# A change to a kernel

A Trainium2 kernel in Tile. Each change is traced through the code before it is run; then its result is given, and at the end why.

## The inputs

From the reference program:

~~~python
D_MODEL = 1024
BATCH = 1
SEQ = 1024
DEPTH = 2
GRID_W = 64
CTX_LEN = 256
NORM_EPS = 1e-6
NA_HEADS = 4
NA_HEAD_DIM = 64
NA_ROWS = 8
NA_COLS = 16
NA_QCOLS = 16
NA_KCOLS = NA_QCOLS + NA_COLS
NA_WIDTH = NA_HEADS * NA_HEAD_DIM
DF_HEADS = 4
DF_HEAD_DIM = 32
DF_WIDTH = DF_HEADS * 2 * DF_HEAD_DIM
DF_Q_BLOCK = 128
ROPE_BASE = 10000.0
SSM_HEADS = 8
SSM_HEAD_DIM = 64
SSM_D_INNER = SSM_HEADS * SSM_HEAD_DIM
SSM_GROUPS = 2
SSM_STATE = 128
SSM_CONV = 5
SSM_CHUNK = 128
SSM_CONV_DIM = SSM_D_INNER + 2 * SSM_GROUPS * SSM_STATE
D_MIX = NA_WIDTH + DF_WIDTH + SSM_D_INNER
IN_SPLITS = (NA_WIDTH, NA_WIDTH, NA_WIDTH, DF_WIDTH, DF_WIDTH, DF_WIDTH, SSM_D_INNER, SSM_CONV_DIM, 2 * SSM_HEADS)
IN_COLS = sum(IN_SPLITS)
D_FF = 2816
FFN_CONV = 3
kernel_name = 'hymba_style_na_diff_ssd_block'
~~~

The reference program's inputs, by name, type and shape:

~~~text
x: float32 [1, 1024, 1024]
c: float32 [1, 1024]
ctx: float32 [1, 256, 1024]
c_ctx: float32 [1024]
w_ada: float32 [2, 1024, 6144]
b_ada: float32 [2, 6144]
g_mix: float32 [2, 1024]
g_ffn: float32 [2, 1024]
w_in: float32 [2, 1024, 3088]
na_q_gain: float32 [2, 64]
na_k_gain: float32 [2, 64]
na_rpb: float32 [2, 4, 15, 31]
df_q_gain: float32 [2, 32]
df_k_gain: float32 [2, 32]
df_lambda: float32 [2, 4, 32]
df_subln: float32 [2, 64]
ssm_conv_w: float32 [2, 5, 1024]
ssm_conv_b: float32 [2, 1024]
ssm_dt_bias: float32 [2, 2, 8]
ssm_a_log: float32 [2, 2, 8]
ssm_d: float32 [2, 8]
ssm_norm: float32 [2, 512]
w_out: float32 [2, 1024, 1024]
ffn_w_up: float32 [2, 1024, 5632]
ffn_conv_w: float32 [2, 3, 2816]
ffn_conv_b: float32 [2, 2816]
ffn_w_down: float32 [2, 2816, 1024]
~~~

## The kernel

This version passes the check below. Parts that the changes do not touch are left out, as marked.

~~~python
from contextlib import ExitStack, contextmanager
import math
import numpy as np
import concourse.bass as bass
import concourse.tile as tile
from concourse import mybir
from concourse._compat import with_exitstack
F32 = mybir.dt.float32
F32R = mybir.dt.float32r
ACTF = mybir.ActivationFunctionType
ALU = mybir.AluOpType
AX = mybir.AxisListType
PSUM = bass.MemoryType.PSUM
DRAM = bass.MemoryType.DRAM
D = 1024
KT = 8
SEQ = 1024
CTX = 256
T = SEQ + CTX
NL = 2
GRID_W = 64
EPS = 1e-6
NF = 22
# ... lines 24 to 29 stand in the diff
V_CW = 0
V_CB = V_CW + 40
V_FW = V_CB + 8
V_FB = V_FW + 66
V_NAQ = V_FB + 22
V_NAK = V_NAQ + 1
V_DFQ = V_NAK + 1
V_DFK = V_DFQ + 1
V_SUB = V_DFK + 1
# ... lines 39 to 65 left out
def hybrid_kernel(ctx, tc, xin, cc, w_ada, bada, gmf, w_in, w_dt, w_out, w_up, w_dn, vec, cst, rope, nab, out):
    nc = tc.nc
    V, S, G, PE, SP = nc.vector, nc.scalar, nc.gpsimd, nc.tensor, nc.sync
    const = ctx.enter_context(tc.tile_pool(name="const", bufs=1))
# ... lines 70 to 91 left out
    w_p = ctx.enter_context(tc.tile_pool(name="w", bufs=3))
    mm_p = ctx.enter_context(tc.tile_pool(name="mm", bufs=3, space=PSUM))
    ps_p = ctx.enter_context(tc.tile_pool(name="ps", bufs=1, space=PSUM))
    dr = ctx.enter_context(tc.tile_pool(name="dr", bufs=1, space=DRAM))
    @contextmanager
    def prio(off):
        p0 = tc.cur_priority
        tc.cur_priority = p0 + off
        yield
        tc.cur_priority -= off
    def at_prio(gen, off):
        while True:
            with prio(off):
                if next(gen, "end") == "end":
                    return
            yield
    def phase(name, side="left"):
        return tc.tile_pool(name=name, bufs=1, side=side, reuse_waits="tile")
    bg = [iter(())]
    bg_rate = [1.0]
    bg_due = [0.0]
    def bg_step():
        bg_due[0] += bg_rate[0]
        while bg_due[0] >= 1.0:
            bg_due[0] -= 1.0
            next(bg[0], None)
    def bg_finish():
        for _ in bg[0]:
            pass
    cs = const.tile([128, NCST], F32, name="cs")
    SP.dma_start(out=cs, in_=cst)
    vc = const.tile([128, NL, NV], F32, name="vc")
    SP.dma_start(out=vc, in_=vec)
    ccs = const.tile([128, KT, 2], F32, name="ccs")
    SP.dma_start(out=ccs, in_=cc)
    bad = const.tile([128, NL, 48], F32, name="bad")
    SP.dma_start(out=bad, in_=bada)
    gm = const.tile([128, NL, 2, KT], F32, name="gm")
    SP.dma_start(out=gm, in_=gmf)
# ... lines 131 to 137 left out
    sil = ccs
    act(out=sil, in_=ccs, func=ACTF.Silu)
    sil4 = const.tile([128, KT, 4], F32R, name="sil4")
    V.tensor_copy(out=sil4[:, :, 0:2], in_=sil)
    V.tensor_tensor(out=sil4[:, :, 2:4], in0=sil, in1=sil4[:, :, 0:2].bitcast(F32), op=ALU.subtract)
    mods = [const.tile([128, 6, KT, 2], F32, name=f"mods{l}") for l in range(NL)]
    amod = [const.tile([128, 2, KT, 2], F32, name=f"amod{l}") for l in range(NL)]
    ALLC = [(0, 512), (512, 512), (1024, 256)]
    MAINC = ALLC[:2]
    hH = [[None] * 3 for _ in range(KT)]
    hL = [[None] * 3 for _ in range(KT)]
    hp = [None, None]
    def open_h(nm):
        hp[0] = ExitStack()
        hp[1] = hp[0].enter_context(tc.tile_pool(name=nm, bufs=1, side="right", reuse_waits="tile"))
    def close_h():
        hp[0].close()
    def new_h(ci=None):
        h_p = hp[1]
        for i, (_, n) in enumerate(ALLC):
            if ci is None or ci == i:
                for k in range(KT):
                    hH[k][i] = h_p.tile([128, n], F32R, tag=f"hH{k}_{i}", name=f"hH{k}_{i}")
                    hL[k][i] = h_p.tile([128, n], F32R, tag=f"hL{k}_{i}", name=f"hL{k}_{i}")
    def hsl(hx, k, t0, n):
        ci = t0 // 512
        o = t0 - ALLC[ci][0]
        return hx[k][ci][:, o:o + n]
    def load_raw(src, pool=None):
        w = (pool or w_p).tile([128, 1024], F32, tag="wr", name="wr", bufs=6 if pool else 2)
        SP.dma_start(out=w, in_=src)
        return w
    def load_w(src, eng=None):
        wr = load_raw(src)
# ... lines 172 to 176 left out
    def mmt(n=512):
        return mm_p.tile([128, 512], F32, tag="mm", name="mm")
    def pst(tag, bufs):
        return ps_p.tile([128, 512], F32, tag=tag, name=tag, bufs=bufs)
    def split(out_h, out_l, src, eng=None):
        S.copy(out=out_h, in_=src)
        (eng or V).tensor_tensor(out=out_l, in0=src, in1=out_h.bitcast(F32), op=ALU.subtract)
    def ada_half(l, s, e, split_w, pool=None):
        pa = pst("o", 1)
        nr = 4 if split_w else 2
        for j in range(4):
            src = w_ada[l, j * 256:(j + 1) * 256, s * 1024 + e * 512:s * 1024 + (e + 1) * 512] \
                .rearrange("(k p) c -> p k c", k=2)
            if split_w:
                ws = load_w(src, V)
            else:
                ws = (load_raw(src, pool),)
            for i, w in enumerate(ws):
                for kk in range(2):
                    k = 2 * j + kk
                    st = sil4[:, k] if split_w else sil[:, k]
                    PE.matmul(pa[0:nr, :], st, w[:, kk * 512:(kk + 1) * 512],
# ... lines 199 to 220 stand in the diff
            for e in range(2):
# ... lines 222 to 241 stand in the diff
        for _ in range(n):
            next(side[0], None)
    def side_finish():
        for _ in side[0]:
            pass
    def norm_temps(pool):
        tl = lambda nm, n=512: pool.tile([128, n], F32, name=nm)
        return dict(acc=[tl(f"acc{i}", n) for i, (_, n) in enumerate(ALLC)], sq=[tl("sq0"), tl("sq1")],
                    rv=tl("rv"), nt=[tl(f"nt{i}") for i in range(4)])
    def norm_sq(tmp, ci, k, xv):
        n = ALLC[ci][1]
        acc = tmp["acc"][ci][:, :n]
        if k == 0:
            act(out=acc, in_=xv, func=ACTF.Square)
        else:
            sq = tmp["sq"][k % 2][:, :n]
            act(out=sq, in_=xv, func=ACTF.Square)
            V.tensor_tensor(out=acc, in0=acc, in1=sq, op=ALU.add)
    def norm_apply(tmp, l, i, xt, ci):
        c0, n = ALLC[ci]
        w = 1 if c0 >= SEQ else 0
        acc = tmp["acc"][ci][:, :n]
        pm = pst("t", 2)
        PE.matmul(pm[:, :n], C(C_ONE), acc, start=True, stop=True)
        rs = acc
        rstd(rs, pm[:, :n], 1.0 / D, tmp["rv"][:, :n], tmp["sq"][0][:, :n])
        new_h(ci)
        for k in range(KT):
            t = tmp["nt"][k % len(tmp["nt"])][:, :n]
            V.tensor_tensor(out=t, in0=xt[k][:, c0:c0 + n], in1=rs, op=ALU.mult)
            act(out=t, in_=t, func=ACTF.Identity,
                scale=amod[l][:, i, k, w:w + 1], bias=mods[l][:, 3 * i, k, w:w + 1])
            oh, ol = hH[k][ci], hL[k][ci]
            V.tensor_copy(out=oh, in_=t)
            (G if k % 2 else V).tensor_tensor(out=ol, in0=t, in1=oh.bitcast(F32), op=ALU.subtract)
    def rstd(out, ps, scale, v, t=None):
# ... lines 278 to 286 left out
        V.scalar_tensor_tensor(out=out, in0=v, scalar=1.5, in1=out, op0=ALU.add, op1=ALU.mult)
    def proj_chunk(wh, wl, c0, n, evac):
        ps = mmt()
        for k in range(KT):
            ks = slice(k * 128, (k + 1) * 128)
            r = hsl(hH, k, c0, n)
            PE.matmul(ps[:, :n], wh[:, ks], r, start=(k == 0), stop=False)
            PE.matmul(ps[:, :n], wh[:, ks], hsl(hL, k, c0, n), start=False, stop=False)
            PE.matmul(ps[:, :n], wl[:, ks], r, start=False, stop=(k == KT - 1))
        evac(ps[:, :n], c0, n)
        bg_step()
    def proj(src, chunks, evac):
        wh, wl = load_w(src)
        for c0, n in chunks:
            proj_chunk(wh, wl, c0, n, evac)
    def proj_many(srcs, chunks, evacs):
        ws = [load_w(x) for x in srcs]
        for c0, n in chunks:
            for (wh, wl), ev in zip(ws, evacs):
                proj_chunk(wh, wl, c0, n, ev)
    def proj_tm(src2, tiles, evac):
        w2 = [load_w(s) for s in src2]
        for t in tiles:
            ps = mmt()
            for k in range(KT):
                wh, wl = w2[k // 4]
                ks = slice((k % 4) * 256, (k % 4 + 1) * 256)
                th, tl = hsl(hH, k, t * 128, 128), hsl(hL, k, t * 128, 128)
                PE.matmul(ps[:, :256], th, wh[:, ks], start=(k == 0), stop=False)
                PE.matmul(ps[:, :256], th, wl[:, ks], start=False, stop=False)
                PE.matmul(ps[:, :256], tl, wh[:, ks], start=False, stop=(k == KT - 1))
            evac(ps[:, :256], t)
            bg_step()
    ud = [dr.tile([8, 128, T], F32, name=f"ud{l}") for l in range(NL)]
    zd = [dr.tile([4, 128, T], F32, name=f"zd{l}") for l in range(NL)]
    qkd = [dr.tile([2, 2, 2, 128, T], F32, name=f"qkd{l}") for l in range(NL)]
    nqd = [dr.tile([2, 2, 2, 128, T], F32, name=f"nqd{l}") for l in range(NL)]
    nvd = [dr.tile([T, 256], F32, name=f"nvd{l}") for l in range(NL)]
    ydd = [dr.tile([8, 2, 128, T], F32, name=f"ydd{l}") for l in range(NL)]
    xtd = [dr.tile([10, 128, 512], F32, name=f"xtd{l}") for l in range(NL)]
    std = [dr.tile([10, 128, 512], F32, name=f"std{l}") for l in range(NL)]
    pvd = [dr.tile([2, 10, 128, 512], F32, name=f"pvd{l}") for l in range(NL)]
    xd = dr.tile([KT, 128, SEQ], F32, name="xd")
    def dfproj(l, dfv, qchunks, lam, gq, gnq, sub, lam_init):
        NT = 10
        with phase(f"dp_{l}", "right") as p:
# ... lines 333 to 339 left out
            V.tensor_reduce(out=ls, in_=lp, axis=AX.X, op=ALU.add)
# ... lines 341 to 343 left out
            V.tensor_scalar(out=lam, in0=lam, scalar1=lam_init, scalar2=None, op0=ALU.add)
# ... lines 345 to 347 left out
            def dfqk(iq, b):
                gain = gq if iq == 0 else vcol(l, V_DFK)
                def ev(ps, c0, n):
                    tl = lambda nm, bufs=2, dt=F32: p.tile([128, 512], dt, tag=nm, name=nm, bufs=bufs)[:, :n]
                    oh, ol = tl("qoh", 2, F32R), tl("qol", 2, F32R)
                    qs, sq, rs, qn = tl("qs"), ol.bitcast(F32), tl("qrs"), tl("qn")
                    act(out=sq, in_=ps, func=ACTF.Square)
                    pm = pst("t", 2)[:, :n]
                    PE.matmul(pm, C(C_BD32), sq, start=True, stop=True)
                    rstd(rs, pm, 1.0 / 32, oh.bitcast(F32), sq)
                    V.scalar_tensor_tensor(out=qn, in0=ps, scalar=gain, in1=rs, op0=ALU.mult, op1=ALU.mult)
                    if c0 < SEQ:
                        pr = pst("t", 2)[:, :n]
                        PE.matmul(pr, C(C_ROPE), qn, start=True, stop=True)
                        G.tensor_tensor(out=qn, in0=qn, in1=rp[:, 0, c0:c0 + n], op=ALU.mult)
                        V.tensor_tensor(out=qs, in0=pr, in1=rp[:, 1, c0:c0 + n], op=ALU.mult)
                        V.tensor_tensor(out=qn, in0=qn, in1=qs, op=ALU.add)
                    split(oh, ol, qn)
                    SP.dma_start(out=qkd[l][iq, b, 0, :, c0:c0 + n], in_=oh.bitcast(F32))
                    SP.dma_start(out=qkd[l][iq, b, 1, :, c0:c0 + n], in_=ol.bitcast(F32))
# ... lines 368 to 374 left out
    def mixer(l):
        full = l == 0
        qchunks = ALLC if full else MAINC
        NT = 10
        ph = ExitStack()
        keep = ph.enter_context(phase(f"keep{l}"))
        dts = keep.tile([128, NT, 16], F32, name="dts")
        la = keep.tile([128, NT, 16], F32, name="la")
        ecs = keep.tile([128, NT, 16], F32, name="ecs")
# ... lines 384 to 388 left out
        with phase(f"m1_{l}") as p:
            pads = []
            for i in range(2):
# ... lines 392 to 394 left out
                pads.append(pd)
            def xbc_ev(b):
                pd = pads[b % 2]
                def ev(ps, c0, n):
                    o = 2 + c0 if c0 < SEQ else 1030
                    S.copy(out=pd[:, o:o + n], in_=ps)
                return ev
            def xbc_conv(b):
# ... lines 403 to 405 left out
                V.tensor_scalar(out=a, in0=pd[:, 0:1284], scalar1=vcol(l, cw), scalar2=vcol(l, V_CB + b),
                                op0=ALU.mult, op1=ALU.add)
                for j in range(1, 5):
                    V.scalar_tensor_tensor(out=a, in0=pd[:, j:j + 1284], scalar=vcol(l, cw + j), in1=a,
                                           op0=ALU.mult, op1=ALU.add)
                act(out=a, in_=a, func=ACTF.Silu)
                SP.dma_start(out=ud[l][b, :, 0:SEQ], in_=a[:, 0:SEQ])
                SP.dma_start(out=ud[l][b, :, SEQ:T], in_=a[:, 1028:1284])
            MARK(nc, f'xbc{l}')
            proj_many([w_in[l, B_XBC + b] for b in range(2)], ALLC, [xbc_ev(b) for b in range(2)])
# ... lines 416 to 420 left out
            for b in range(2, 8):
                proj(w_in[l, B_XBC + b], ALLC, xbc_ev(b))
# ... lines 423 to 425 left out
        da = ExitStack()
        dfv = da.enter_context(phase(f"dfv{l}")).tile([128, NT, 256], F32, name="dfv")
        with phase(f"sw{l}") as sp:
          dte = sp.tile([128, NT, 16], F32, name="dte")
          tot = sp.tile([128, NT, 16], F32, name="tot")
          with phase(f"dtp{l}") as p:
            MARK(nc, f'dt{l}')
            wdr = p.tile([128, KT, 16], F32, name="wdr")
            SP.dma_start(out=wdr, in_=w_dt[l].rearrange("p (k c) -> p k c", k=KT))
            wdt = p.tile([128, KT, 32], F32R, name="wdt")
            V.tensor_copy(out=wdt[:, :, 0:16], in_=wdr)
            V.tensor_tensor(out=wdt[:, :, 16:32], in0=wdr, in1=wdt[:, :, 0:16].bitcast(F32), op=ALU.subtract)
            dt32 = p.tile([32, T], F32, name="dt32")
            for c0, n in ALLC:
                ps = mmt()
                for k in range(KT):
                    PE.matmul(ps[0:32, :n], wdt[:, k], hsl(hH, k, c0, n), start=(k == 0), stop=False)
                    PE.matmul(ps[0:32, :n], wdt[:, k], hsl(hL, k, c0, n), start=False, stop=(k == KT - 1))
                V.tensor_copy(out=dt32[:, c0:c0 + n], in_=ps[0:32, :n])
            pd_ = pst("t", 2)
            for t in range(NT):
                PE.matmul(pd_[:, t * 16:(t + 1) * 16], dt32[:, t * 128:(t + 1) * 128], C(C_I16, 16, 32),
                          start=True, stop=True)
            sm = lambda nm: p.tile([128, NT, 16], F32, name=nm)
            x0, ax, e, u, lu, um, eq = [sm(nm) for nm in ("sx", "sax", "se", "su", "slu", "sum_", "seq")]
            V.tensor_tensor(out=x0, in0=pd_[:, 0:160].rearrange("p (t c) -> p t c", t=NT),
                            in1=vc[:, l, V_DTB:V_DTB + 16].unsqueeze(1).to_broadcast([128, NT, 16]), op=ALU.add)
# ... lines 453 to 455 left out
            V.tensor_scalar(out=u, in0=e, scalar1=1.0, scalar2=None, op0=ALU.add)
            act(out=lu, in_=u, func=ACTF.Ln)
            V.tensor_scalar(out=um, in0=u, scalar1=-1.0, scalar2=None, op0=ALU.add)
            V.tensor_scalar(out=eq, in0=um, scalar1=0.0, scalar2=None, op0=ALU.is_equal)
            V.tensor_tensor(out=um, in0=um, in1=eq, op=ALU.add)
            V.reciprocal(out=um, in_=um)
            V.tensor_tensor(out=lu, in0=lu, in1=um, op=ALU.mult)
            V.tensor_tensor(out=lu, in0=lu, in1=eq, op=ALU.add)
            V.tensor_tensor(out=lu, in0=lu, in1=e, op=ALU.mult)
            V.scalar_tensor_tensor(out=dts, in0=x0, scalar=0.0, in1=lu, op0=ALU.max, op1=ALU.add)
            ea = p.tile([128, 16], F32, name="ea")
            act(out=ea, in_=vc[:, l, V_ALOG:V_ALOG + 16], func=ACTF.Exp)
            V.scalar_tensor_tensor(out=la, in0=dts, scalar=-1.0, in1=ea.unsqueeze(1).to_broadcast([128, NT, 16]),
                                   op0=ALU.mult, op1=ALU.mult)
            lam2 = la.rearrange("p t c -> p (t c)")
            for dst, mf, mb in ((dte, C_SE, C_PE), (ecs, C_PI, C_SI), (tot, C_ONE, None)):
                pm = pst("t", 2)
                PE.matmul(pm[:, 0:160], C(mf), lam2, start=True, stop=True)
                v = pm[:, 0:160].rearrange("p (t c) -> p t c", t=NT)
                if mb is None:
                    act(out=dst, in_=v, func=ACTF.Exp)
                else:
                    act(out=dst[:, :, 0:8], in_=v[:, :, 0:8], func=ACTF.Exp)
                    pm2 = pst("t", 2)
                    PE.matmul(pm2[:, 0:160], C(mb), lam2, start=True, stop=True)
                    v2 = pm2[:, 0:160].rearrange("p (t c) -> p t c", t=NT)
                    act(out=dst[:, :, 8:16], in_=v2[:, :, 8:16], func=ACTF.Exp)
            V.tensor_tensor(out=dte, in0=dte, in1=dts, op=ALU.mult)
          if True:
            p = sp
            MARK(nc, f'sweep{l}')
            ssd_states(l, p, dte, tot, full)
            MARK(nc, f'z{l}')
            silu_tables()
            def zblk(b):
                def ev(ps, c0, n):
                    z = p.tile([128, 512], F32, tag="z", name="z", bufs=2)
                    act(out=z[:, :n], in_=ps, func=ACTF.Silu)
                    SP.dma_start(out=zd[l][b, :, c0:c0 + n], in_=z[:, :n])
                proj(w_in[l, B_Z + b], qchunks, ev)
            for b in range(4):
                zblk(b)
                side_step(3)
# ... lines 499 to 507 stand in the diff
            gain = gnq if iq == 0 else vcol(l, V_NAK)
            def ev(ps, c0, n):
                tl = lambda nm, dt=F32, bufs=2: np_.tile([128, 512], dt, tag=nm, name=nm, bufs=bufs)[:, :n]
                qs, ol = tl("aqs"), tl("aqsq", F32R)
                sq = ol.bitcast(F32)
                act(out=sq, in_=ps, func=ACTF.Square)
                pm = pst("t", 2)[:, :n]
                PE.matmul(pm, C(C_BD64), sq, start=True, stop=True)
                oh = tl("aoh", F32R)
                rstd(sq, pm, 1.0 / 64, oh.bitcast(F32))
                V.scalar_tensor_tensor(out=qs, in0=ps, scalar=gain, in1=sq, op0=ALU.mult, op1=ALU.mult)
                if iq == 0 and c0 < SEQ:
                    ohv = oh.rearrange("p (j r c) -> p r j c", j=4, r=8)
                    olv = ol.rearrange("p (j r c) -> p r j c", j=4, r=8)
                    qv = qs.rearrange("p (r j c) -> p r j c", j=4, r=8)
                else:
                    ohv, olv, qv = oh, ol, qs
                S.copy(out=ohv, in_=qv)
                G.tensor_tensor(out=olv, in0=qv, in1=ohv.bitcast(F32), op=ALU.subtract)
                SP.dma_start(out=nqd[l][iq, b, 0, :, c0:c0 + n], in_=oh.bitcast(F32))
                SP.dma_start(out=nqd[l][iq, b, 1, :, c0:c0 + n], in_=ol.bitcast(F32))
            proj(w_in[l, (B_NAQ, B_NAK)[iq] + b], ALLC if iq else qchunks, ev)
        MARK(nc, f'naproj{l}')
        for b in range(2):
# ... lines 532 to 539 stand in the diff
        def df_stream():
            ks = {}
            units = [(b, qt, hh) for b in range(2) for qt in range(10 if full else 8) for hh in range(2)]
            held = {}
# ... lines 544 to 550 stand in the diff
                ks[b] = t
            def load_q(b, qt):
                t = p.tile([128, 4, 128], F32R, tag="qst", name="qst", bufs=2)
                for j in range(4):
                    SP.dma_start(out=t[32 * j:32 * j + 32].bitcast(F32),
                                 in_=qkd[l][0, b, j % 2, :, qt * 128:qt * 128 + 128]
                                 .rearrange("(m d) t -> d m t", m=4))
                qst[b, qt] = t
            def keys(qt):
                k0, nk = (0, T) if qt < 8 else (SEQ, CTX)
                return k0, nk, [(c, min(512, nk - c)) for c in range(0, nk, 512)]
            def scores(b, qt, hh):
                if b not in ks:
                    load_k(b)
                if (b, qt) not in qst:
                    load_q(b, qt)
                k0, nk, kch = keys(qt)
                es = []
                sums = p.tile([128, 2], F32, tag="sums", name="sums", bufs=4)
                for m in range(2):
                    mi = hh * 2 + m
# ... lines 572 to 578 stand in the diff
                    nm = p.tile([128, 1], F32, tag="nm", name="nm", bufs=4)
                    V.tensor_reduce(out=nm, in_=mx[:, 0:len(kch)], axis=AX.X, op=ALU.max, negate=True)
                    act(out=e[:, 0:nk], in_=e[:, 0:nk], func=ACTF.Exp, bias=nm, accum_out=sums[:, m:m + 1])
                    es.append(e)
                V.reciprocal(out=sums, in_=sums)
                r1 = p.tile([128, 1], F32, tag="r1", name="r1", bufs=4)
                V.tensor_tensor(out=r1, in0=sums[:, 1:2], in1=lam, op=ALU.mult)
                G.tensor_scalar(out=es[1][:, 0:nk], in0=es[1][:, 0:nk], scalar1=r1, scalar2=1.0,
                                op0=ALU.mult, op1=ALU.mult)
                V.scalar_tensor_tensor(out=es[0][:, 0:nk], in0=es[0][:, 0:nk], scalar=sums[:, 0:1],
                                       in1=es[1][:, 0:nk], op0=ALU.mult, op1=ALU.subtract)
                held[b, qt, hh] = es[0]
            def turn(b, qt, hh):
                k0, nk, kch = keys(qt)
                e0 = held[b, qt, hh]
                ac = []
                for c, n in kch:
                    at = p.tile([128, n], F32, tag=f"at{n}", name="at", bufs=n // 128)
                    tp = pst("t", 2)
                    for i in range(n // 128):
                        PE.transpose(tp[:, i * 128:(i + 1) * 128], e0[:, c + i * 128:c + (i + 1) * 128], ident)
                    S.copy(out=at[:, :n], in_=tp[:, :n])
                    ac.append(at)
                held[b, qt, hh] = ac
            def values(b, qt):
                g0, gn = (qt // 4 * 4, 4) if qt < 8 else (8, 2)
                qi = qt - g0
                if qi == 0:
                    po[b] = pst("o", 1)
                k0, nk, kch = keys(qt)
                nkt = nk // 128
                for kt in range(nkt):
                    for hh in range(2):
                        hd = 2 * b + hh
                        PE.matmul(po[b][64 * hh:64 * hh + 64, qi * 128:(qi + 1) * 128],
                                  dfv[:, k0 // 128 + kt, hd * 64:(hd + 1) * 64],
# ... lines 615 to 624 left out
                pm = pst("t", 2)[:, :n]
                PE.matmul(pm, C(C_BD64), sq, start=True, stop=True)
                rstd(sq, pm, 1.0 / 64, oh.bitcast(F32))
                V.scalar_tensor_tensor(out=sq, in0=pv, scalar=sub, in1=sq, op0=ALU.mult, op1=ALU.mult)
                split(oh, sq, sq, G)
                SP.dma_start(out=ydd[l][2 + b, 0, :, c0:c0 + n], in_=oh.bitcast(F32))
                SP.dma_start(out=ydd[l][2 + b, 1, :, c0:c0 + n], in_=sq)
            for i in range(len(units) + 1):
                if i < len(units):
                    scores(*units[i])
                if i > 0:
                    b, qt, hh = units[i - 1]
                    turn(b, qt, hh)
# ... lines 638 to 645 stand in the diff
            nv = nv_p.tile([128, 256], F32, tag="nv", name="nv", bufs=2)
            S.copy(out=nv, in_=ps)
            SP.dma_start(out=nvd[l][t * 128:(t + 1) * 128, :], in_=nv)
        proj_tm([w_in[l, B_NAV], w_in[l, B_NAV + 1]], range(NT), evn)
        bg[0] = iter(())
        nvx.close()
# ... lines 652 to 672 stand in the diff
        return a.rearrange("p (h d) -> p h d", h=8)
    def bc8(a, c, d):
        return a[:, c, 8 * d:8 * d + 8].unsqueeze(2).to_broadcast([128, 8, 64])
    def ssd_states(l, p, dte, tot, full):
        order = [8, 9] + list(range(8))
        prev = None
        for i, c in enumerate(order):
            ux = p.tile([128, 6, 128], F32, tag="ux", name="ux", bufs=2)
            SP.dma_start(out=ux, in_=ud[l][0:6, :, c * 128:(c + 1) * 128].rearrange("b p t -> p b t"))
            xt = p.tile([128, 512], F32, tag="xt", name="xt", bufs=2)
            bt = p.tile([128, 256], F32, tag="bt", name="bt", bufs=2)
            tp = pst("t", 2)
            for j in range(4):
                PE.transpose(tp[:, j * 128:(j + 1) * 128], ux[:, j], ident)
            S.copy(out=xt, in_=tp)
            if c < 8 or full:
                SP.dma_start(out=xtd[l][c], in_=xt)
            tp = pst("t", 2)
            for j in range(2):
                PE.transpose(tp[:, j * 128:(j + 1) * 128], ux[:, 4 + j], ident)
            S.copy(out=bt, in_=tp[:, 0:256])
            for d in range(2):
# ... lines 695 to 697 left out
                G.tensor_tensor(out=v8(xw), in0=v8(xt), in1=bc8(dte, c, d), op=ALU.mult)
                st = pst("s", 2)
                for g in range(2):
                    PE.matmul(st[:, g * 256:(g + 1) * 256], bt[:, g * 128:(g + 1) * 128],
# ... lines 702 to 706 left out
                else:
                    nxt = p.tile([128, 512], F32, tag="pf", name="pf", bufs=2)
                    if prev is None:
                        V.tensor_copy(out=nxt, in_=st)
                    else:
                        V.tensor_tensor(out=v8(nxt), in0=v8(prev), in1=bc8(tot, c, 0), op=ALU.mult)
                        V.tensor_tensor(out=nxt, in0=nxt, in1=st, op=ALU.add)
                    prev = nxt
                    if order[i + 1] < 8 or full:
                        SP.dma_start(out=pvd[l][0, order[i + 1]], in_=nxt)
        prev = None
        for c in range(9, 0, -1):
            sb = p.tile([128, 512], F32, tag="sb", name="sb", bufs=2)
            SP.dma_start(out=sb, in_=std[l][c])
            if prev is not None:
                nxt = p.tile([128, 512], F32, tag="pf", name="pf", bufs=2)
                G.tensor_tensor(out=v8(nxt), in0=v8(prev), in1=bc8(tot, c, 1), op=ALU.mult)
                G.tensor_tensor(out=nxt, in0=nxt, in1=sb, op=ALU.add)
            else:
                nxt = sb
            prev = nxt
            if c - 1 < 8 or full:
                SP.dma_start(out=pvd[l][1, c - 1], in_=nxt)
    def ssd_out(l, p, c, dts, la, ecs):
# ... lines 731 to 739 left out
        SP.dma_start(out=ux, in_=ud[l][:, :, t0:t0 + 128].rearrange("b p t -> p b t"))
        xt = p.tile([128, 512], F32, tag="xt", name="xt", bufs=1)
        SP.dma_start(out=xt, in_=xtd[l][c])
# ... lines 743 to 746 left out
        xd = []
        for d in range(2):
            t = p.tile([128, 512], F32, tag=f"xd{d}", name="xd", bufs=1)
            G.tensor_tensor(out=v8(t), in0=v8(xt), in1=bc8(dts, c, d), op=ALU.mult)
            xd.append(t)
        pcb = pst("s", 2)
        for g in range(2):
            PE.matmul(pcb[:, g * 128:(g + 1) * 128], ux[:, 4 + g], ux[:, 6 + g], start=True, stop=True)
        cbm = []
        for nm, mk in (("cbu", C_PI), ("cbl", C_SI)):
            t = p.tile([128, 2, 128], F32, tag=nm, name=nm, bufs=1)
            V.tensor_tensor(out=t, in0=pcb[:, 0:256].rearrange("p (g i) -> p g i", g=2),
                            in1=C(mk).unsqueeze(1).to_broadcast([128, 2, 128]), op=ALU.mult)
            cbm.append(t)
        offs = []
        for d in dirs:
            po = pst("s", 2)
            for g in range(2):
                PE.matmul(po[:, g * 256:(g + 1) * 256], ux[:, 6 + g], pv[d][:, g * 256:(g + 1) * 256],
                          start=True, stop=True)
            yo = p.tile([128, 512], F32, tag=f"yo{d}", name="yo", bufs=1)
            V.tensor_tensor(out=v8(yo), in0=v8(po), in1=bc8(ecs, c, d), op=ALU.mult)
            offs.append(yo)
        if len(offs) == 2:
            G.tensor_tensor(out=offs[0], in0=offs[0], in1=offs[1], op=ALU.add)
        Ms = [None, None]
        def decay(g):
            pd = pst("s", 2)
            for hh in range(4):
                h = 4 * g + hh
                mf = p.tile([128, 128], F32, tag="mf", name="mf", bufs=4)
                G.tensor_scalar(out=mf, in0=C(C_SE), scalar1=la[:, c, h:h + 1], scalar2=1.0, op0=ALU.mult,
                                op1=ALU.mult)
                PE.matmul(pd[:, hh * 128:(hh + 1) * 128], mf, C(C_PI), start=True, stop=False)
                mb = p.tile([128, 128], F32, tag="mf", name="mb", bufs=4)
                G.tensor_scalar(out=mb, in0=C(C_PE), scalar1=la[:, c, 8 + h:9 + h], scalar2=1.0, op0=ALU.mult,
                                op1=ALU.mult)
                PE.matmul(pd[:, hh * 128:(hh + 1) * 128], mb, C(C_SI), start=False, stop=True)
            mm_ = p.tile([128, 2, 4, 128], F32, tag="M", name="M", bufs=2)
            act(out=mm_[:, 1], in_=v4(pd), func=ACTF.Exp)
            for d in range(2):
                V.tensor_tensor(out=mm_[:, d], in0=mm_[:, 1],
                                in1=cbm[d][:, g].unsqueeze(1).to_broadcast([128, 4, 128]), op=ALU.mult)
            Ms[g] = mm_
        py = [None]
        def out_pair(g):
            if g == 0:
                py[0] = pst("o", 1)
# ... lines 795 to 809 left out
        py = py[0]
        y = p.tile([128, 4, 128], F32, tag="y", name="y", bufs=1)
        zt = p.tile([128, 4, 128], F32, tag="zt", name="zt", bufs=1)
        SP.dma_start(out=zt, in_=zd[l][:, :, t0:t0 + 128].rearrange("b p t -> p b t"))
# ... lines 814 to 816 left out
        V.tensor_tensor(out=y, in0=y, in1=zt, op=ALU.mult)
        act(out=zt, in_=y, func=ACTF.Square)
        pm = pst("s", 2)
# ... lines 820 to 832 left out
    def ssd_all(l, p, dts, la, ecs, full):
        n = 10 if full else 8
        gs = [ssd_out(l, p, c, dts, la, ecs) for c in range(n)]
        next(gs[0])
        yield
        for c in range(n):
            next(gs[c])
            yield
            next(gs[c])
            yield
            if c + 1 < n:
                next(gs[c + 1])
                yield
            next(gs[c], None)
            yield
    KCOL = [0, 8, 24, 32]
    def natt(l, p, full):
# ... lines 850 to 865 left out
                kk = p.tile([128, T], F32R, tag=f"nk{e}", name="nk")
# ... lines 867 to 882 left out
        def scores(b, t, e):
            loc = t < 8
            nk = 640 if loc else 256
# ... lines 886 to 920 left out
        def turn(b, t, e):
            nk = 640 if t < 8 else 256
# ... lines 923 to 931 left out
        def values(b, t):
# ... lines 933 to 939 left out
            vw, vx, _ = kv[b]
            po = pst("s", 2)[:, 0:128]
            for kt in range(nkt):
                for e in range(2):
                    hs = slice(64 * e, 64 * e + 64)
# ... lines 945 to 948 left out
                    PE.matmul(po[hs, :], vv, held[b, t, e][:, kt * 128:(kt + 1) * 128],
# ... lines 950 to 958 left out
            if qi == (3 if loc else 1):
                c0, gw = (g * 512, 512) if loc else (SEQ, CTX)
                SP.dma_start(out=ydd[l][b, 0, :, c0:c0 + gw], in_=yh[:, 0:gw].bitcast(F32))
                SP.dma_start(out=ydd[l][b, 1, :, c0:c0 + gw], in_=yl[:, 0:gw])
# ... lines 963 to 966 left out
        for i in range(len(units) + 1):
# ... lines 968 to 974 left out
            yield
    def ffn(l, xt):
        full = l == 0
        chunks = ALLC if full else MAINC
        last = l == NL - 1
        with phase(f"ffn{l}") as p:
# ... lines 981 to 984 left out
            W = 1282 if full else 1024
            def gate_ev(f):
                pad = pads[f % 2]
                def ev(ps, c0, n):
                    o = 1 + c0 if c0 < SEQ else 1027
                    S.copy(out=pad[:, o:o + n], in_=ps)
                return ev
            def up(f, gate_done=False):
                pad = pads[f % 2]
                if not gate_done:
                    proj(w_up[l, 2 * f], chunks, gate_ev(f))
                a = p.tile([128, 1282], F32, tag="fa", name="fa", bufs=1)
                fw = V_FW + 3 * f
                V.tensor_scalar(out=a[:, :W], in0=pad[:, 0:W], scalar1=vcol(l, fw), scalar2=vcol(l, V_FB + f),
                                op0=ALU.mult, op1=ALU.add)
                for j in range(1, 3):
                    V.scalar_tensor_tensor(out=a[:, :W], in0=pad[:, j:j + W], scalar=vcol(l, fw + j), in1=a[:, :W],
                                           op0=ALU.mult, op1=ALU.add)
                act(out=a[:, :W], in_=a[:, :W], func=ACTF.Silu)
                gh = p.tile([128, T], F32R, tag="gh", name="gh", bufs=3)
                gl = p.tile([128, T], F32R, tag="gl", name="gl", bufs=3)
# ... lines 1006 to 1012 left out
                proj(w_up[l, 2 * f + 1], chunks, evv)
                return gh, gl
            def down(f0, hid, fin):
                tmp = None
                if fin and not last:
                    e0 = p.tile([128, T], F32R, tag="gh", name="gh", bufs=3).bitcast(F32)
                    e1 = p.tile([128, T], F32R, tag="gl", name="gl", bufs=3).bitcast(F32)
                    fa = p.tile([128, 1282], F32, tag="fa", name="fa", bufs=1)
                    tmp = dict(acc=[pads[0][:, 0:512], pads[0][:, 512:1024], pads[1][:, 0:256]],
                               sq=[pads[1][:, 256:768], pads[1][:, 768:1280]], rv=fa[:, 0:512],
                               nt=[e0[:, 0:512], e1[:, 0:512], e0[:, 512:1024], e1[:, 512:1024]])
                ws = [load_w(w_dn[l, (f0 + i) * 128:(f0 + i + 1) * 128, :]) for i in range(len(hid))]
                steps = [(o, c) for o in range(KT) for c in chunks]
                if fin:
                    steps = [(o, c) for c in chunks for o in range(KT)]
                for o, (c0, n) in steps:
                    os_ = slice(o * 128, (o + 1) * 128)
                    ps = mmt()[:, :n]
                    for i, (gh, gl) in enumerate(hid):
                        wh, wl = ws[i]
                        PE.matmul(ps, wh[:, os_], gh[:, c0:c0 + n], start=(i == 0), stop=False)
                        PE.matmul(ps, wh[:, os_], gl[:, c0:c0 + n], start=False, stop=False)
                        PE.matmul(ps, wl[:, os_], gh[:, c0:c0 + n], start=False, stop=(i == len(hid) - 1))
                    w = 1 if c0 >= SEQ else 0
                    xv = xt[o][:, c0:c0 + n]
                    V.scalar_tensor_tensor(out=xv, in0=ps, scalar=mods[l][:, 5, o, w:w + 1], in1=xv,
                                           op0=ALU.mult, op1=ALU.add)
                    if fin and last:
                        SP.dma_start(out=out[o * 128:(o + 1) * 128, c0:c0 + n], in_=xv)
                    elif fin:
                        ci = c0 // 512
                        if o == 0 and ci == 0:
                            exp_tables()
                        norm_sq(tmp, ci, o, xv)
                        if c0 < SEQ:
                            SP.dma_start(out=xd[o, :, c0:c0 + n], in_=xv)
                        if o == 1 and ci > 0:
                            norm_apply(tmp, l + 1, 0, xt, ci - 1)
                if fin and not last:
                    norm_apply(tmp, l + 1, 0, xt, 2)
            ws = [load_w(w_up[l, 0]), load_w(w_up[l, 2])]
            for ci, (c0, n) in enumerate(chunks):
                for f in range(2):
                    proj_chunk(*ws[f], c0, n, gate_ev(f))
            for f in range(0, NF, 2):
                hid = []
# ... lines 1059 to 1075 stand in the diff
                proj(w_out[l, o], [(c0, n)], ev)
                norm_sq(tmp, ci, o, xv)
                if ci > 0 and o == 1:
                    norm_apply(tmp, l, 1, xt, ci - 1)
        norm_apply(tmp, l, 1, xt, len(chunks) - 1)
    open_h("h0")
    with phase("n0") as p:
        x0 = [p.tile([128, T], F32, name=f"x0_{k}") for k in range(KT)]
        tmp = norm_temps(p)
        for k in range(KT):
            SP.dma_start(out=x0[k][:, 0:512], in_=xin[:, k, 0:512])
        MARK(nc, 'ada0')
        for _ in ada_stream(0, range(2), False, p):
            pass
        for c0, n in ALLC[1:]:
            for k in range(KT):
                SP.dma_start(out=x0[k][:, c0:c0 + n], in_=xin[:, k, c0:c0 + n])
        MARK(nc, 'norm0')
        exp_tables()
        for ci, (c0, n) in enumerate(ALLC):
            for k in range(KT):
                norm_sq(tmp, ci, k, x0[k][:, c0:c0 + n])
        for ci in range(3):
            norm_apply(tmp, 0, 0, x0, ci)
    for l in range(NL):
        mixer(l)
        with phase(f"x{l}") as xp:
            xt = [xp.tile([128, T], F32, name=f"xt{l}_{k}") for k in range(KT)]
# ... lines 1104 to 1110 stand in the diff
    close_h()
_INS = ['xin', 'cc', 'w_ada', 'bada', 'gmf', 'w_in', 'w_dt', 'w_out', 'w_up', 'w_dn', 'vec', 'cst', 'rope', 'nab']
_OUTS = [((1024, 1024), 'float32')]
def _consts():
    f = np.float32
    c = np.zeros((128, NCST), f)
    i = np.arange(128)
    c[:, C_ID:C_ID + 128] = np.eye(128, dtype=f)
    c[:, C_ONE:C_ONE + 128] = 1.0
# ... lines 1120 to 1140 left out
def _na_index():
# ... lines 1142 to 1151 left out
    ws = np.clip(qc - 8, 0, GRID_W - 16)
    ok = (kr >= rs) & (kr < rs + wr) & (kc >= ws) & (kc < ws + 16)
    dr = np.clip(kr - r + 7, 0, 14)
    dc = np.clip(kc - qc, -15, 15) + 15
    return ok, dr, dc
def _layout(inp):
# ... lines 1158 to 1161 left out
    a['xin'] = xc.T.reshape(KT, 128, T).transpose(1, 0, 2)
    a['cc'] = np.stack([g['c'][0], g['c_ctx']], -1).reshape(KT, 128, 2).transpose(1, 0, 2)
    a['w_ada'] = g['w_ada']
    a['bada'] = g['b_ada'].reshape(NL, 48, 128).transpose(2, 0, 1)
    a['gmf'] = np.stack([g['g_mix'], g['g_ffn']], 1).reshape(NL, 2, KT, 128).transpose(3, 0, 1, 2)
    def blocks(w):
        n = w.shape[-1] // 128
        return w.reshape(NL, KT, 128, n, 128).transpose(0, 3, 2, 1, 4).reshape(NL, n, 128, 1024)
# ... lines 1170 to 1175 left out
    a['w_dt'] = sdt.reshape(NL, KT, 128, 16).transpose(0, 2, 1, 3).reshape(NL, 128, 128)
    a['w_out'] = blocks(g['w_out'])
# ... lines 1178 to 1186 left out
    for off, nm, n in ((V_NAQ, 'na_q_gain', 64), (V_NAK, 'na_k_gain', 64), (V_DFQ, 'df_q_gain', 32),
                       (V_DFK, 'df_k_gain', 32), (V_SUB, 'df_subln', 64)):
        vec[:, :, off] = g[nm][:, pp % n].T
    for q in range(4):
        vec[:, :, V_DSK + q] = g['ssm_d'][:, 2 * q + pp // 64].T
# ... lines 1192 to 1197 left out
    ok, dr, dc = _na_index()
    a['nab'] = np.where(ok, g['na_rpb'][:, :, dr, dc], f(NBIG))
    return a
def kernel(**inputs):
# ... lines 1202 to 1207 left out
    for name in _INS:
        a = np.ascontiguousarray(lay[name])
        arrays[f"in_{name}_dram"] = a
        args.append(nc.dram_tensor(f"in_{name}_dram", a.shape, mybir.dt.from_np(a.dtype), kind="ExternalInput").ap())
    for i, (shape, dtype) in enumerate(_OUTS):
        dt = mybir.dt.from_np(np.dtype(dtype))
        args.append(nc.dram_tensor(f"out_{i}_dram", shape, dt, kind="ExternalOutput").ap())
# ... lines 1215 to 1217 left out
    return np.ascontiguousarray(r.results[0]["out_0_dram"].T)[None]
~~~

## The check

Each version is built for the chip and then run in the instruction-level simulator with its race detector on. The run must end, and the outputs must be finite and agree with the reference within bounds. A version can fail by a data race, a semaphore race, a deadlock, NaN or inf, wrong values, a read of memory that it has not written, or a refusal by the build. The simulator fills memory that was never written with NaN and refuses most reads of bytes that still belong to an earlier tile. Tile gives a tile its slot at its first write; tiles of one tag take their slots in the order in which the code first writes them, while other ready work may be reordered; a deadlock over slots is found when the kernel is built. The race detector takes semaphore waits and drains, with what follows from them, as order. Queue order serves between TensorE's matmuls and transposes, except in the row-tile case below; on another engine it does not order a compute instruction's write after an earlier compute instruction's read, whatever the distance. It also counts as data races, when nothing orders them, two engines on one PSUM bank and 32-partition quadrant, reads included; two matmuls from different row tiles of one tiling mode into one bank and quadrant; and two Pool instructions in which different Q7 cores both read or both write the same 16 partitions, the cores being counted from each operand's start partition. A wait on an engine's compute instruction covers its earlier compute instructions. Most reads of SBUF or PSUM bytes last written under another tensor's name are refused, padding included.

## Change 1, to the kernel above

~~~diff
--- before.py
+++ after.py
@@ -24,6 +24,7 @@
 NBIG = -1e30
 EB = 5
 SR = 1.4
+NE = 5
 PA = 4000
 PD = 0
 MARK = lambda *a: None
@@ -199,22 +200,22 @@
                               start=(k == 0 and i == 0), stop=(k == KT - 1 and i == len(ws) - 1))
             if j < 3:
                 yield
-        ada_finish(l, s, e, pa, nr)
+        ada_finish(l, s, 4 * e, 4, pa, nr)
         yield
-    def ada_finish(l, s, e, pa, nr):
+    def ada_finish(l, s, k0, nk, pa, nr):
         row = const.tile([4, 512], F32, tag="arow", name="arow")
-        V.tensor_copy(out=row[0:nr], in_=pa[0:nr, :])
+        V.tensor_copy(out=row[0:nr, 0:nk * 128], in_=pa[0:nr, 0:nk * 128])
         pm = pst("t", 2)
-        for k in range(4):
+        for k in range(nk):
             PE.matmul(pm[:, 2 * k:2 * k + 2], row[0:nr, k * 128:(k + 1) * 128], C(C_S2, 2, nr), start=True, stop=True)
-        ks = slice(4 * e, 4 * e + 4)
-        V.tensor_tensor(out=mods[l][:, s, ks], in0=pm[:, 0:8].rearrange("p (k r) -> p k r", r=2),
-                        in1=bad[:, l, s * 8 + 4 * e:s * 8 + 4 * e + 4].unsqueeze(2).to_broadcast([128, 4, 2]),
+        ks = slice(k0, k0 + nk)
+        V.tensor_tensor(out=mods[l][:, s, ks], in0=pm[:, 0:2 * nk].rearrange("p (k r) -> p k r", r=2),
+                        in1=bad[:, l, s * 8 + k0:s * 8 + k0 + nk].unsqueeze(2).to_broadcast([128, nk, 2]),
                         op=ALU.add)
         if s in (1, 4):
             i = 0 if s == 1 else 1
             V.scalar_tensor_tensor(out=amod[l][:, i, ks], in0=mods[l][:, s, ks], scalar=1.0,
-                                   in1=gm[:, l, i, ks].unsqueeze(2).to_broadcast([128, 4, 2]),
+                                   in1=gm[:, l, i, ks].unsqueeze(2).to_broadcast([128, nk, 2]),
                                    op0=ALU.add, op1=ALU.mult)
     def ada_stream(l, sections, split_w=True, pool=None):
         for s in sections:
@@ -222,20 +223,23 @@
                 yield from ada_half(l, s, e, split_w, pool)
     def ada_native(pool, todo):
         def loads(l, s, e):
-            return [load_raw(w_ada[l, j * 256:(j + 1) * 256, s * 1024 + e * 512:s * 1024 + (e + 1) * 512]
-                             .rearrange("(k p) c -> p k c", k=2), pool) for j in range(4)]
-        todo = [(l, s, e) for l, s in todo for e in range(2)]
+            ws = []
+            for j in range(2):
+                w = pool.tile([128, 4, 256], F32, tag="wa", name="wa", bufs=4)
+                SP.dma_start(out=w, in_=w_ada[l, j * 512:(j + 1) * 512, s * 1024 + e * 256:s * 1024 + (e + 1) * 256]
+                             .rearrange("(k p) c -> p k c", k=4))
+                ws.append(w)
+            return ws
+        todo = [(l, s, e) for l, s in todo for e in range(4)]
         nxt = loads(*todo[0])
-        yield
         for i, (l, s, e) in enumerate(todo):
             ws = nxt
+            if i + 1 < len(todo):
+                nxt = loads(*todo[i + 1])
             pa = pst("s", 2)
             for k in range(KT):
-                PE.matmul(pa[0:2, :], sil[:, k], ws[k // 2][:, (k % 2) * 512:(k % 2 + 1) * 512],
-                          start=(k == 0), stop=(k == KT - 1))
-            if i + 1 < len(todo):
-                nxt = loads(*todo[i + 1])
-            ada_finish(l, s, e, pa, 2)
+                PE.matmul(pa[0:2, 0:256], sil[:, k], ws[k // 4][:, k % 4], start=(k == 0), stop=(k == KT - 1))
+            ada_finish(l, s, 2 * e, 2, pa, 2)
             yield
     side = [iter(())]
     def side_step(n=1):
@@ -499,9 +503,10 @@
             side_finish()
             exp_tables()
         sd = ExitStack()
-        bg[0] = ssd_all(l, sd.enter_context(phase(f"ts{l}")), dts, la, ecs, full)
+        bg[0] = ssd_all(l, sd.enter_context(phase(f"ts{l}", "right")), dts, la, ecs, full)
         bg_rate[0] = SR
         dfproj(l, dfv, qchunks, lam, gq, gnq, sub, lam_init)
+        ksp = [da.enter_context(phase(f"dk{l}"))]
         npx = ExitStack()
         np_ = npx.enter_context(phase(f"np_{l}", "right"))
         def naqk(iq, b):
@@ -532,8 +537,8 @@
             naqk(1, b)
             naqk(0, b)
         bg_finish()
+        npx.close()
         sd.close()
-        npx.close()
         nvx = ExitStack()
         nv_p = nvx.enter_context(phase(f"nv_{l}", "right"))
         p = da.enter_context(phase(f"da_{l}"))
@@ -544,7 +549,7 @@
             qst = {}
             po = {}
             def load_k(b):
-                t = (p if b == 0 else ksp[0]).tile([128, 4, T], F32R, tag="ks", name="ks")
+                t = ksp[0].tile([128, 4, T], F32R, tag="ks", name="ks")
                 for j in range(4):
                     SP.dma_start(out=t[32 * j:32 * j + 32].bitcast(F32),
                                  in_=qkd[l][1, b, j // 2].rearrange("(m d) t -> d m t", m=4))
@@ -572,7 +577,7 @@
                     e = p.tile([128, T], F32, tag="e", name="e", bufs=EB)
                     mx = p.tile([128, 4], F32, tag="mx", name="mx", bufs=4)
                     for ci, (c, n) in enumerate(kch):
-                        s_ = mmt()[:, :n]
+                        s_ = (mmt() if wide[0] else pst("s", 2))[:, :n]
                         PE.matmul(s_, qst[b, qt][:, mi], ks[b][:, mi, k0 + c:k0 + c + n], start=True, stop=True)
                         V.tensor_scalar(out=e[:, c:c + n], in0=s_, scalar1=1.0, scalar2=None,
                                         op0=ALU.mult, op1=ALU.max, accum_out=mx[:, ci:ci + 1])
@@ -638,8 +643,8 @@
                     if hh:
                         values(b, qt)
                 yield
-        ksp = [None]
-        dfs = at_prio(df_stream(), PD)
+        wide = [False]
+        dfs = df_stream()
         bg[0] = dfs
         bg_rate[0] = 1.0
         def evn(ps, t):
@@ -652,21 +657,28 @@
         close_h()
         MARK(nc, f'tail{l}')
         todo = [(0, 5), (1, 0), (1, 1)] if full else [(1, 2), (1, 3), (1, 4), (1, 5)]
+        wide[0] = True
         with phase(f"tn{l}", "right") as p2:
             nu = 40 if full else 32
-            ksp[0] = p2
-            streams = [(dfs, nu - NT), (natt(l, p2, full), nu), (at_prio(ada_native(p2, todo), PA), 2 * len(todo))]
+            nd = 28 if full else 24
+            streams = [(dfs, nd - NT), (natt(l, p2, full), nu), (at_prio(ada_native(p2, todo), PA), 4 * len(todo))]
             total = max(n for _, n in streams)
             done = [0] * len(streams)
-            for i in range(total + 2):
+            for i in range(total):
                 for j, (g, n) in enumerate(streams):
-                    while done[j] * total <= i * n and done[j] <= n:
+                    while done[j] * total < (i + 1) * n:
                         done[j] += 1
-                        if next(g, "end") == "end":
-                            done[j] = n + 1
-            for g, _ in streams:
+                        next(g, None)
+            for g, _ in streams[1:]:
                 for _ in g:
                     pass
+        wide[0] = False
+        bg[0] = dfs
+        bg_rate[0] = (nu - nd) / NE
+        open_h(f"h{l + 1}")
+        out_early(l)
+        bg_finish()
+        bg_rate[0] = 1.0
         da.close()
         ph.close()
     def v8(a):
@@ -1059,17 +1071,39 @@
                 for i in range(2):
                     hid.append(up(f + i, f == 0))
                 down(f, hid, f == NF - 2)
+    xe = dr.tile([NE, 128, 512], F32, name="xe")
+    def load_y(l, ci):
+        c0, n = ALLC[ci]
+        new_h(ci)
+        for k in (4, 5, 6, 7, 0, 1, 2, 3):
+            for e in range(2):
+                SP.dma_start(out=(hH, hL)[e][k][ci].bitcast(F32), in_=ydd[l][k, e, :, c0:c0 + n])
+    def x_src(l, o, c0, n):
+        return xin[:, o, c0:c0 + n] if l == 0 else xd[o, :, c0:c0 + n]
+    def out_early(l):
+        load_y(l, 0)
+        with phase(f"oe{l}", "right") as p:
+            for o in range(NE):
+                xv = p.tile([128, 512], F32, tag="xv", name="xv", bufs=2)
+                SP.dma_start(out=xv, in_=x_src(l, o, 0, 512))
+                def ev(ps, c0, n):
+                    V.scalar_tensor_tensor(out=xv, in0=ps, scalar=mods[l][:, 2, o, 0:1], in1=xv,
+                                           op0=ALU.mult, op1=ALU.add)
+                proj(w_out[l, o], [(0, 512)], ev)
+                SP.dma_start(out=xe[o], in_=xv)
     def outproj(l, xt, tmp):
         chunks = ALLC if l == 0 else MAINC
         for ci, (c0, n) in enumerate(chunks):
             w = 1 if c0 >= SEQ else 0
-            new_h(ci)
-            for k in (2, 3, 4, 5, 6, 7, 0, 1):
-                for e in range(2):
-                    SP.dma_start(out=(hH, hL)[e][k][ci].bitcast(F32), in_=ydd[l][k, e, :, c0:c0 + n])
-            for o in range(KT):
+            if ci == 0:
+                for o in range(NE):
+                    SP.dma_start(out=xt[o][:, 0:512], in_=xe[o])
+                    norm_sq(tmp, 0, o, xt[o][:, 0:512])
+            else:
+                load_y(l, ci)
+            for o in range(0 if ci else NE, KT):
                 xv = xt[o][:, c0:c0 + n]
-                SP.dma_start(out=xv, in_=xin[:, o, c0:c0 + n] if l == 0 else xd[o, :, c0:c0 + n])
+                SP.dma_start(out=xv, in_=x_src(l, o, c0, n))
                 def ev(ps, c0, n, o=o, xv=xv):
                     V.scalar_tensor_tensor(out=xv, in0=ps, scalar=mods[l][:, 2, o, w:w + 1], in1=xv,
                                            op0=ALU.mult, op1=ALU.add)
@@ -1104,7 +1138,6 @@
             MARK(nc, f'out{l}')
             with phase(f"n2_{l}") as p:
                 tmp = norm_temps(p)
-                open_h(f"h{l + 1}")
                 outproj(l, xt, tmp)
             MARK(nc, f'ffn{l}')
             ffn(l, xt)
~~~

### Trace

**1. Hunks in order.**
- `NE = 5` is a new constant.
- `ada_finish` takes `k0, nk` and writes `row[0:nr, 0:nk*128]`, `mods` and `amod` over `k0:k0+nk`.
- `ada_native` loads two `wa` tiles of [128,4,256] per quarter section (tag `wa`, 4 slots), and its PSUM use shrinks to `pa[0:2, 0:256]`.
- `ts{l}` moves to the right side, and `dk{l}` opens on the left.
- `npx` now closes before `sd`.
- `load_k` always uses `ksp[0]`.
- `scores` takes `mm` or `s` banks according to `wide[0]`.
- The tail runs `dfs` for only `nd` units in total, then `out_early` runs with the rest of `dfs` in `bg`.
- DRAM tile `xe` [5,128,512], `load_y`, `x_src` and `out_early` are new.
- `outproj` reads `xe` for chunk 0, o = 0..4.
- `open_h` moves from the n2 phase to before `out_early`.

**2. `ada_finish`.** Does the narrower row leave unwritten bytes that are then read? With nk=2, columns 0:256 of `row` are written, and the transposing matmuls read `row[0:nr, k*128:(k+1)*128]` for k = 0 and 1, which is 0:256. `pm[:, 0:4]` is written by two matmuls and read as `pm[:, 0:2*nk]`. The old half call passes k0=4e, nk=4, as before. For e=3, k0=6 and `ks` is 6:8, so eight columns are covered over e = 0..3. `range(nk)` closes it.

**3. `ada_native`.** Weight j covers rows j*512..j*512+511 as k=4 blocks, so `ws[k // 4][:, k % 4]` is block k, [128,256]. The loads for item i+1 are emitted before the matmuls of item i: two tiles live and two new, which fits `bufs=4`. Item i+2's tiles reuse the slots of item i, whose matmuls were emitted one trip earlier. No slot cycle arises. `4 * len(todo)` equals the number of yields (12 for layer 0, 16 for layer 1), and `for g, _ in streams[1:]` drains whatever remains.

**4. Pool nesting.** On the right: h, then `ts`, then the dfproj phase (opened and closed inside), then `np_`. Closing `npx` and then `sd` is last-in-first-out. After that come `nv`, `close_h`, `tn`, `open_h`, `oe`. On the left: `keep`, `dfv`, `dk`, `da_`, and `da.close()` unwinds them. No fault shows; the space total cannot be formed from the printed lines.

**5. `ks` and PSUM.** Both b=0 and b=1 use tag `ks` in `dk`, a pool of one buffer. `load_k(1)` is emitted inside `scores` of the first b=1 unit, after every b=0 score matmul was emitted, so the new tile waits only on earlier instructions. `wide[0]` is assigned before `dfs` is first advanced. With `wide[0]` false, scores take `s` while the projections take `mm`; both are separate tags, and Tile serialises bank reuse.

**6. How far has `dfs` run when `out_early` starts?** For layer 0, units number 2*10*2 = 40, and the generator makes 41 trips. Trip i does `scores(*units[i])`, then `turn` for units[i-1], then `values(b, qt)` if that unit's hh is 1, then `yield`. So n calls of `next` run trips 0..n-1, and the last unit turned is n-2.

First source: `proj_tm(..., range(NT), evn)` calls `bg_step` ten times at rate 1.0. Any carried remainder below 1 still gives one `next` per step, so there are 10 calls. Could the 1.4 remainder round up to a second call? Its first trips leave about 0.4, 0.8, 0.2, 0.6 and 0.9999999999999996; the last plus 1.0 is still below 2.0. So 10 stands. `bg[0] = iter(())` then stops it.

Second source: the tail, with n = 28-10 = 18 and total = max(18, 40, 12) = 40. At i=0, `done*40 < 18` gives one call. At i=20 the bound is 378, so done reaches 10. At i=39 the bound is 720, so done reaches 18 and stops. `streams[1:]` leaves `dfs` out of the drain. The total is 28 calls, trips 0..27.

**7. Which `ydd` columns are then written?** In layer 0 the units of b=1 start at index 20; unit (1, 3, 1) has index 20 + 3*2 + 1 = 27. Its `turn` and `values(1, 3)` belong to trip 28. Trip 27 scores unit 27 and turns unit 26, (1, 3, 0), whose hh is 0, so `values` is not called. After 28 calls the latest `values` was `values(1, 2)`.

The store for group qt 0..3 is `SP.dma_start(out=ydd[l][2 + b, 0, :, c0:c0 + n], in_=oh.bitcast(F32))`. Lines 615 to 624, which hold its condition, are left out. Under any condition, query tile 3 of heads 2 and 3 has not been accumulated into `po[1]`, so columns 384:512 cannot have been produced.

**8. What reads them?** `out_early` begins with `load_y(l, 0)`, before any `proj` and therefore before any `bg_step`. It issues `in_=ydd[l][k, e, :, c0:c0 + n]` with c0=0 and n=512 for k = 4,5,6,7,0,1,2,3. The k=3 pair is `ydd[l][3, 0..1, :, 0:512]`. Does another writer of row 3 exist? natt stores `ydd[l][b, ...]` with b in 0..1; the ssd rows are printed only as far as the load order suggests, 4..7. Row 3 comes only from `values(1, ·)`.

Could Tile place the later store ahead of this load? The load is traced first, so the later write becomes a write-after-read on it, and the load is the earlier party. The dependency keeps the wrong order; it is not an unordered race.

Layer 1 repeats it: 32 units, b=1 starting at 16, (1, 3, 1) at index 23, needing trip 24, while nd = 24 gives trips 0..23.

**9. Remaining places.** Rows 0 and 1 are complete because natt is drained; row 2 came at trip 8. `xe` is written for o = 0..4 before `outproj` reads it, under the same tile name. `mods[l][:, 2]` for layer 1 is filled by the drained `ada_native`. `xv` has two slots, and `ev` runs inside its own trip.

**10. Weighing.** The one certain fault is the off-by-one between `nd` and the one-trip delay of `values`: `load_y(0, 0)` fetches `ydd[0][3, :, :, 0:512]` before its store exists. Those DRAM bytes have never been written in layer 0, so a refused or flagged read of unwritten memory is expected first. If the simulator let the DMA copy the fill, NaN would then reach the w_out matmuls through `hH[3][0]`. A race is not expected, since the later store is ordered behind the load. The forecast is a failure by a read of unwritten memory.

Verdict before the run: it reads memory that it has not written, or goes out of bounds (chance of passing: 6 in 100).

### Result

The version produced NaN or inf.

~~~text
NonfiniteError: ydd0_99 has 65536 nan elements, 100%
~~~

## Trying a fix

Steps 6 to 8 found this. 65536 is 128 × 512: one load by `load_y(0, 0)` from `ydd0_99`, all NaN, fitting the unstored row 3. `nd` must count the extra trip that calls `values(1, 3)`: 29 calls in layer 0, 25 in layer 1.

~~~diff
--- before.py
+++ after.py
@@ -661,5 +661,5 @@
         with phase(f"tn{l}", "right") as p2:
             nu = 40 if full else 32
-            nd = 28 if full else 24
+            nd = 29 if full else 25
             streams = [(dfs, nd - NT), (natt(l, p2, full), nu), (at_prio(ada_native(p2, todo), PA), 4 * len(todo))]
             total = max(n for _, n in streams)
~~~

Ten calls in `proj_tm` and 19 or 15 in the tail now run trip 28 or 24, so `values(1, 3)` precedes `load_y`; its store likely follows there, though its condition is left out. The rate becomes 11/5 or 7/5, and `bg_finish` still drains the rest. No tile or pool grows. The main risk is a second fault in the new pool order, in PSUM use or in `out_early` that the NaN hid. Chance of passing: 88 in 100.

The patched version passed the check.

The run confirms that 29 and 25 calls suffice in the simulator, including the likely store after `values`, whose condition is left out; nothing was run on a chip. The patch cures the fault. It gives up one trip of `df_stream` that could have overlapped `out_early`; the early projections themselves stay. The changed pool order, the `s` banks for scores and the rate were tested only together with the rest.

## Why change 1 failed

The deciding rule is Tile's: it takes dependencies from the order in which the code traces accesses, so by itself it does not make a load traced ahead of its store follow that store. Before the change, the tail drained every stream, `dfs` included, and `outproj` issued the loads of `ydd` afterwards. A chip would be harmed too: the load would fetch whatever HBM held. The NaN itself is the simulator's fill.

The trace in hindsight. The cause was reached. Steps 6, 7 and 8 decided it, and their counts hold.

Step 1 is loose in "for only `nd` units in total": `nd` counts calls, and `nd` calls finish only `nd` - 1 units, as step 6 shows. Step 4 is false in letting `da.close()` unwind `keep` as well: it closes `dfv`, `dk` and `da_`, and `keep` is closed by `ph.close()` right after it, which does no harm.

Step 10 is false in "a refused or flagged read of unwritten memory is expected first" so far as it means a refusal: the run reported NaN in the DRAM tensor itself. That is not quite its second branch either, since the message names no later matmul. The verdict's class, a read of unwritten memory or out of bounds, was therefore not the one reported, although the unwritten bytes are the cause.

Step 7 left the store's condition open, since its lines are left out, and its conclusion did not need it. The 100% count indicates that none of the 512 columns was written, not only 384:512. Step 8's rows 4 to 7 for the ssd output rested on left-out lines. The patched version passed, which fits them and settles the space total that step 4 left open. No second fault showed.

To carry over. When a generator that finishes unit i one trip later is split by a call budget, count calls rather than units, and check that the last store the next reader needs falls inside the budget for every layer.
